# A change to a kernel

A Trainium2 kernel in Tile. Each change is traced through the code before it is run; then its result is given, and at the end why.

## The inputs

From the reference program:

~~~python
D_MODEL = 1024
BATCH = 1
SEQ = 1024
DEPTH = 1
GRID_W = 64
CTX_LEN = 256
D_FOURIER = 256
FOURIER_GROUPS = 4
D_CONV = 256
CONV_WIDTH = 31
N_NA_HEADS = 8
NA_HEAD_DIM = 64
D_NA = N_NA_HEADS * NA_HEAD_DIM
WIN_ROWS = 8
WIN_COLS = 16
QKV_START = D_FOURIER + 2 * D_CONV
KV_START = QKV_START + D_NA
D_IN = QKV_START + 3 * D_NA
D_MIX = D_FOURIER + D_CONV + D_NA
D_FF = 4 * D_MODEL
N_MOD = 6
RMS_EPS = 1e-6
LN_EPS = 1e-5
kernel_name = "hymba_style_fourier_conformer_natten_dit"
_drawn_inputs = setup_inputs
def setup_inputs(seed: int = 0) -> dict:
    key = jax.random.key(seed)
    ks = jax.random.split(key, 24)
    def nrm(k, shape, scale):
        return jax.random.normal(k, shape, jnp.float32) * scale
    return {
        "x": nrm(ks[0], (BATCH, SEQ, D_MODEL), 1.0),
        "c": nrm(ks[1], (BATCH, D_MODEL), 1.0),
        "ctx": nrm(ks[2], (BATCH, CTX_LEN, D_MODEL), 1.0),
        "c_ctx": nrm(ks[3], (D_MODEL,), 1.0),
        "ada_w": nrm(ks[4], (DEPTH, D_MODEL, N_MOD * D_MODEL), D_MODEL ** -0.5),
        "ada_b": nrm(ks[5], (DEPTH, N_MOD * D_MODEL), 0.02),
        "norm1_g": 1.0 + nrm(ks[6], (DEPTH, D_MODEL), 0.05),
        "norm2_g": 1.0 + nrm(ks[7], (DEPTH, D_MODEL), 0.05),
        "w_in": nrm(ks[8], (DEPTH, D_MODEL, D_IN), D_MODEL ** -0.5),
        "w_fourier": nrm(ks[9], (DEPTH, D_FOURIER, D_FOURIER), D_FOURIER ** -0.5),
        "conv_dw_w": nrm(ks[10], (DEPTH, CONV_WIDTH, D_CONV), CONV_WIDTH ** -0.5),
        "conv_dw_b": nrm(ks[11], (DEPTH, D_CONV), 0.02),
        "conv_norm_g": 1.0 + nrm(ks[12], (DEPTH, D_CONV), 0.05),
        "conv_norm_b": nrm(ks[13], (DEPTH, D_CONV), 0.02),
        "conv_pw_w": nrm(ks[14], (DEPTH, D_CONV, D_CONV), D_CONV ** -0.5),
        "conv_pw_b": nrm(ks[15], (DEPTH, D_CONV), 0.02),
        "na_rpb": nrm(ks[16], (DEPTH, N_NA_HEADS, 2 * WIN_ROWS - 1, 2 * WIN_COLS - 1), 0.1),
        "w_out": nrm(ks[17], (DEPTH, D_MIX, D_MODEL), D_MIX ** -0.5),
        "mlp_w1": nrm(ks[18], (DEPTH, D_MODEL, D_FF), D_MODEL ** -0.5),
        "mlp_w2": nrm(ks[19], (DEPTH, D_FF, D_MODEL), D_FF ** -0.5),
        "final_norm_g": 1.0 + nrm(ks[20], (D_MODEL,), 0.05),
    }
def setup_inputs(seed=0):
    import zlib
    import numpy as np
    out = dict(_drawn_inputs(seed))
    spreads = {}
    factors = {'norm1_g': 3.158,
     'conv_dw_b': 8.0,
     'conv_norm_g': 5.448,
     'conv_norm_b': 27.729,
     'conv_pw_b': 21.424,
     'na_rpb': 8.0}
    for name, (base, spread) in spreads.items():
        noise = np.random.default_rng([zlib.crc32(name.encode()), seed]).standard_normal(out[name].shape)
        drawn = base * np.exp(spread * noise) if base else spread * noise
        out[name] = __import__('jax').numpy.asarray(drawn.astype(out[name].dtype))
    for name, factor in factors.items():
        out[name] = (out[name] * factor).astype(out[name].dtype)
    return out
~~~

## The kernel

This version passes the check below. Parts that the changes do not touch are left out, as marked.

~~~python
from contextlib import ExitStack
import numpy as np
import concourse.bass as bass
import concourse.tile as tile
from concourse import mybir
from concourse.masks import make_identity
F32 = mybir.dt.float32
F32R = mybir.dt.float32r
BF16 = mybir.dt.bfloat16
AF = mybir.ActivationFunctionType
ALU = mybir.AluOpType
AX = mybir.AxisListType
P = 128
D = 1024
NCB = 8
BIG = 1.0e30
RMS_EPS = 1e-6
LN_EPS = 1e-5
C_CC, C_AB, C_NG, C_DW, C_CV = 0, 16, 64, 80, 142
C_END = 150
def f(ap):
    return ap.bitcast(F32)
class Trunk:
    def __init__(self, ctx, tc, I, out, dbg=None):
        self.tc, self.nc, self.I, self.out = tc, tc.nc, I, out
        self.dbg = dbg or {}
        ep = ctx.enter_context
        self.cp = ep(tc.tile_pool(name="cp", bufs=1))
        self.up = ep(tc.tile_pool(name="up", bufs=20))
        self.p5 = ep(tc.tile_pool(name="p5", bufs=5))
        self.p2 = ep(tc.tile_pool(name="p2", bufs=7))
        self.sp = ep(tc.tile_pool(name="sp", bufs=8))
        self.ps2 = ep(tc.tile_pool(name="ps2", bufs=2, space=bass.MemoryType.PSUM))
        self.ps1 = ep(tc.tile_pool(name="ps1", bufs=2, space=bass.MemoryType.PSUM))
        self.bg = []
    def unit(self, shape, dtype, name):
        return self.up.tile(shape, dtype, tag="u", name=name)
    def t5(self, shape, dtype, name):
        return self.p5.tile(shape, dtype, tag="t5", name=name)
    def t2(self, shape, dtype, name):
        return self.p2.tile(shape, dtype, tag="t2", name=name)
    def s1(self, w, name):
        return self.sp.tile([P, w], F32, tag="s1", name=name, bufs=14)
    def big(self, name):
        return self.ps2.tile([P, 1024], F32, tag="S", name=name)
    def bank(self, name, tag="A"):
        return self.ps1.tile([P, 512], F32, tag=tag, name=name)
    def bankx(self, name):
        self.nb = getattr(self, "nb", 0) + 1
        return self.bank(name, "AO"[self.nb % 2])
    def step(self, budget):
        while self.bg and budget > 0:
            try:
                budget -= next(self.bg[0])
            except StopIteration:
                self.bg.pop(0)
    def drain(self, gen=None):
        while self.bg and (gen is None or gen in self.bg):
            try:
                next(self.bg[0])
            except StopIteration:
                self.bg.pop(0)
    def dump(self, name, ap):
        if name in self.dbg:
            self.nc.sync.dma_start(self.dbg[name], ap)
    def mm3(self, out, lh, ll, rh, rl, start, stop):
        mm = self.nc.tensor.matmul
        mm(out, lh, rh, start=start, stop=False)
        mm(out, lh, rl, start=False, stop=False)
        mm(out, ll, rh, start=False, stop=stop)
    def load_raw(self, src, name):
        raw = self.t5([P, 1024], F32, "raw_" + name)
        self.nc.sync.dma_start(raw, src)
        return raw
    def split(self, raw, name, eng=None):
        u = self.unit([P, 2, 1024], F32R, "w_" + name)
        self.nc.scalar.copy(u[:, 0], raw)
        (eng or self.nc.vector).tensor_sub(u[:, 1], raw, f(u[:, 0]))
        return u
    def load_split(self, src, name):
        return self.split(self.load_raw(src, name), name)
    def rstd(self, ssq, n, eps, name):
        nc = self.nc
        r = self.s1(2, name)
        nc.gpsimd.tensor_scalar(r[:, 0:1], ssq, 1.0 / n, eps, op0=ALU.mult, op1=ALU.add)
        nc.gpsimd.tensor_tensor(r[:, 1:2], r[:, 0:1], self.mhalf, op=ALU.pow)
        return r[:, 1:2]
    def ssq(self, x, name):
        junk = self.t2([P, 1024], BF16, "junk_" + name)
        s = self.s1(1, "ssq_" + name)
        self.nc.scalar.activation(junk, x, AF.Square, accum_out=s)
        return s
    def consts(self):
        nc, I, cp = self.nc, self.I, self.cp
        self.cv = cp.tile([P, C_END], F32, name="cv")
        nc.sync.dma_start(self.cv, I["cv"])
        self.ident = cp.tile([P, P], F32, name="ident")
        make_identity(nc, self.ident)
        self.mhalf = cp.tile([P, 1], F32, name="mhalf")
        nc.gpsimd.memset(self.mhalf, -0.5)
        self.ones = cp.tile([P, P], F32, name="ones")
        nc.gpsimd.memset(self.ones, 1.0)
        cv = self.cv
        self.cc = cp.tile([P, 8, 2], F32, name="cc")
        nc.scalar.activation(self.cc.rearrange("p a b -> p (a b)"), cv[:, C_CC:C_CC + 16], AF.Silu)
        self.ab = cv[:, C_AB:C_AB + 48].rearrange("p (j m) -> p j m", m=8)
        self.ng = cv[:, C_NG:C_NG + 16].rearrange("p (j m) -> p j m", m=8)
        self.dw = cv[:, C_DW:C_DW + 62].rearrange("p (t w) -> p t w", w=31)
        self.cvec = cv[:, C_CV:C_CV + 8].rearrange("p (t w) -> p t w", w=4)
        self.ab1 = cp.tile([P, 2, 8], F32, name="ab1")
        nc.vector.tensor_scalar_add(self.ab1[:, 0], self.ab[:, 1], 1.0)
        nc.vector.tensor_scalar_add(self.ab1[:, 1], self.ab[:, 4], 1.0)
        self.G1 = cp.tile([P, 2, 8], F32, name="G1")
        self.SH1 = cp.tile([P, 2, 8], F32, name="SH1")
        self.modc = cp.tile([P, 4, 8], F32, name="modc")
        self.ucol = cp.tile([P, 2, 2], F32, name="ucol")
        self.ufc = cp.tile([P, 2, 2], F32, name="ufc")
    def load_ada(self, s, small):
        nc = self.nc
        if small:
            raws = [self.t5([P, 1024], F32, f"ada{s}_{r}") for r in range(4)]
        else:
            us = [self.unit([P, 2, 1024], F32, f"ada{s}_{r}") for r in range(2)]
            raws = [us[r // 2][:, r % 2] for r in range(4)]
        for r in range(4):
            nc.sync.dma_start(raws[r], self.I["ada_a"][s, r])
        return raws
    def mods_acc(self, acc, raws, r, v):
        eng = self.nc.vector
        for a in range(2):
            c = self.cc[:, 2 * r + a, v:v + 1]
            src = raws[r][:, a * 512:(a + 1) * 512]
            if r == 0 and a == 0:
                eng.tensor_scalar_mul(acc, src, c)
            else:
                eng.scalar_tensor_tensor(acc, src, c, acc, op0=ALU.mult, op1=ALU.add)
    def mods_col(self, s, v, acc):
        self.mods_set(s, v, self.mods_mm(s, v, acc))
    def mods_mm(self, s, v, acc):
        pc = self.bank(f"mc{s}_{v}", "O")
        for c in range(4):
            self.nc.tensor.matmul(pc[:, c:c + 1], acc[:, c * P:(c + 1) * P], self.ones[:, 0:1], start=True, stop=True)
        return pc
    def mods_set(self, s, v, pc):
        nc = self.nc
        m = slice(2 * s, 2 * s + 2)
        nc.vector.tensor_add(self.G1[:, v, m], pc[:, 2:4], self.ab1[:, 0, m])
        nc.vector.tensor_add(self.SH1[:, v, m], pc[:, 0:2], self.ab[:, 0, m])
        nc.vector.tensor_mul(self.G1[:, v, m], self.G1[:, v, m], self.ng[:, 0, m])
    def mods_sum(self, s, v, raws, rs=(0, 1, 2, 3), acc=None):
        if acc is None:
            acc = self.t2([P, 512], F32, f"ma{s}_{v}")
        for r in rs:
            self.mods_acc(acc, raws, r, v)
        return acc
    def norm_evac(self, hi, lo, ps, G, SH, n, name, eng=None):
        nc = self.nc
        t = self.t2([P, n], F32, "ne_" + name)
        nc.scalar.activation(hi, ps, AF.Identity, scale=G, bias=SH)
        nc.vector.tensor_scalar(t, ps, G, SH, op0=ALU.mult, op1=ALU.add)
        (eng or nc.vector).tensor_sub(lo, t, f(hi))
    def norm1(self, pieces):
        nc, I = self.nc, self.I
        self.hn = [None] * 8
        xu = [self.unit([P, 2, 1024], F32, f"x{i}") for i in range(4)]
        def load_x(h):
            for i in range(4 * h, 4 * h + 4):
                nc.sync.dma_start(xu[i // 2][:, i % 2], I["xp"][i])
        def norm_x(lo, hi):
            for i in range(lo, hi):
                xi = xu[i // 2][:, i % 2]
                r = self.rstd(self.ssq(xi, f"x{i}"), D, RMS_EPS, f"rx{i}")
                if i < 6:
                    nc.vector.tensor_scalar_mul(xi, xi, r)
                else:
                    late.append((xi, r))
        def tr(m, h, tag):
            tp = self.bank(f"tp{m}_{h}", tag)
            for q in range(4):
                i = 4 * h + q
                nc.tensor.transpose(tp[:, q * P:(q + 1) * P], xu[i // 2][:, i % 2, m * P:(m + 1) * P], self.ident)
            tps[m, h] = tp
        def ev(m, h, t_eng=None, s_eng=None):
# ... lines 184 to 186 left out
            u = self.hn[m]
            sl = slice(h * 512, h * 512 + 512)
            g, sh = self.G1[:, 0, m:m + 1], self.SH1[:, 0, m:m + 1]
            t = self.t2([P, 512], F32, f"ne{m}_{h}")
            nc.scalar.activation(u[:, 0, sl], tp, AF.Identity, scale=g, bias=sh)
            if t_eng is None:
                nc.scalar.activation(t, tp, AF.Identity, scale=g, bias=sh)
            else:
                t_eng.tensor_scalar(t, tp, g, sh, op0=ALU.mult, op1=ALU.add)
            (s_eng or nc.gpsimd).tensor_sub(u[:, 1, sl], t, f(u[:, 0, sl]))
        def mms(m, h):
            sl = slice(h * 512, h * 512 + 512)
            ws_ = slice(m * P, (m + 1) * P)
            u, mm = self.hn[m], nc.tensor.matmul
            pairs = list(zip(accs, ws))
            for group in ([pairs[:1], pairs[1:]] if (m, h) == (7, 1) else [pairs]):
                for acc, w in group:
                    mm(acc[:, sl], w[:, 0, ws_], u[:, 0, sl], start=(m == 0), stop=False)
                    mm(acc[:, sl], w[:, 1, ws_], u[:, 0, sl], start=False, stop=False)
                for acc, w in group:
                    mm(acc[:, sl], w[:, 0, ws_], u[:, 1, sl], start=False, stop=(m == 7))
        tps, late = {}, []
        load_x(0)
        ada = [self.load_ada(0, False)]
        wr = [self.load_raw(s, f"p{k}") for k, s in enumerate(pieces)]
        load_x(1)
        ada += [self.load_ada(s, False) for s in (1, 2)]
        accs = [self.big(f"acc{k}") for k in range(len(pieces))]
        dve = nc.vector
        norm_x(0, 4)
        tr(0, 0, "A"), tr(1, 0, "A")
        acc = self.mods_sum(0, 0, ada[0])
        ws = [self.split(wr[0], "p0")]
        self.mods_col(0, 0, acc)
        ws.append(self.split(wr[1], "p1", nc.gpsimd))
        ada.append(self.load_ada(3, True))
        ev(0, 0, None, dve), ev(1, 0, dve, dve)
        mms(0, 0), mms(1, 0)
        norm_x(4, 8)
        for xi, r in late:
            nc.scalar.activation(xi, xi, AF.Copy, scale=r)
        tr(2, 0, "A"), tr(3, 0, "A"), tr(0, 1, "O"), tr(1, 1, "O")
        acc = self.mods_sum(1, 0, ada[1])
# ... lines 230 to 232 left out
        acc = self.mods_sum(2, 0, ada[2], (0,))
        self.mods_set(1, 0, pc)
        mms(1, 1)
        tr(2, 1, "O"), tr(3, 1, "O")
# ... lines 237 to 239 left out
        for s in (1, 2, 3):
            m, n = 2 * s, 2 * s + 2
            mms(m, 0), mms(m + 1, 0)
            if s < 3:
                tr(n, 0, "A"), tr(n + 1, 0, "A")
                pc = self.mods_mm(s + 1, 0, acc)
                if s < 2:
                    acc = self.mods_sum(s + 2, 0, ada[s + 2], (0,))
                self.mods_set(s + 1, 0, pc)
                if s < 2:
                    self.mods_sum(s + 2, 0, ada[s + 2], (1, 2, 3), acc)
                else:
                    nc.scalar.activation(self.s1(1, "sg"), self.mhalf, AF.Sigmoid)
                e = (dve, dve) if s == 2 else (None, None)
                ev(n, 0, *e), ev(n + 1, 0)
# ... lines 255 to 259 left out
    def ctx_mods(self, s):
        nc = self.nc
        if s == 0:
            self.cacc = []
        raws = self.load_ada(s, False)
        for r in range(4):
            for a in range(2):
                src = raws[r][:, a * 512:(a + 1) * 512]
                nc.scalar.activation(src, src, AF.Copy, scale=self.cc[:, 2 * r + a, 1:2])
        add = nc.gpsimd.tensor_add
        add(raws[0], raws[0], raws[1])
        add(raws[2], raws[2], raws[3])
        add(raws[0], raws[0], raws[2])
        acc = self.t2([P, 512], F32, f"mx{s}")
        add(acc, raws[0][:, 0:512], raws[0][:, 512:1024])
        self.cacc.append(acc)
    def norm_ctx_rows(self):
        nc, I = self.nc, self.I
        self.xc = xc = self.unit([P, 2, 1024], F32, "xc")
        for i in range(2):
            nc.sync.dma_start(xc[:, i], I["ctxp"][i])
            r = self.rstd(self.ssq(xc[:, i], f"c{i}"), D, RMS_EPS, f"rc{i}")
            nc.scalar.activation(xc[:, i], xc[:, i], AF.Copy, scale=r)
        self.hc = [self.unit([P, 4, 2, 256], F32R, f"hc{g}") for g in range(2)]
    def norm_ctx(self, m2):
        nc = self.nc
        tp = self.bankx(f"tpc{m2}")
        for a in range(2):
            for i in range(2):
                nc.tensor.transpose(tp[:, (2 * a + i) * P:(2 * a + i + 1) * P],
                                    self.xc[:, i, (2 * m2 + a) * P:(2 * m2 + a + 1) * P], self.ident)
        t = self.t2([P, 2, 256], F32, f"nc{m2}")
        m = 2 * m2
        u = self.hc[m // 4][:, m % 4:m % 4 + 2]
        for a in range(2):
            g, sh = self.G1[:, 1, m + a:m + a + 1], self.SH1[:, 1, m + a:m + a + 1]
            nc.scalar.activation(u[:, a, 0], tp[:, a * 256:(a + 1) * 256], AF.Identity, scale=g, bias=sh)
            nc.scalar.activation(t[:, a], tp[:, a * 256:(a + 1) * 256], AF.Identity, scale=g, bias=sh)
        nc.gpsimd.tensor_sub(u[:, :, 1], t, f(u[:, :, 0]))
    def gemv_acc(self, j, acc, wide):
        nc = self.nc
        for kt in range(8):
            if not wide:
                raw = self.t5([P, 1024], F32, f"gr{j}_{kt}")
            else:
                if kt % 2 == 0:
# ... lines 306 to 311 left out
            else:
                nc.vector.scalar_tensor_tensor(acc, raw, c, acc, op0=ALU.mult, op1=ALU.add)
            yield 1.2
    def gemv(self, j, wide=False):
        nc = self.nc
        acc = self.t5([P, 1024], F32, f"ga{j}")
        yield from self.gemv_acc(j, acc, wide)
        ps = self.bank(f"gp{j}")
        for m in range(8):
            nc.tensor.matmul(ps[:, m:m + 1], acc[:, m * P:(m + 1) * P], self.ones[:, 0:1], start=True, stop=True)
        if j == 2:
            nc.vector.tensor_add(self.modc[:, j], ps[:, 0:8], self.ab1[:, 1])
# ... lines 324 to 327 left out
    def gemv_row(self, j, wide):
        nc = self.nc
        acc = self.gacc[j] = [self.t2([P, 512], F32, f"gh{j}_{h}") for h in range(2)]
        for kt in range(8):
            if not wide:
                raw = self.t5([P, 1024], F32, f"gr{j}_{kt}")
            else:
                if kt % 2 == 0:
# ... lines 336 to 339 left out
            for h in range(2):
# ... lines 341 to 343 left out
                else:
                    nc.vector.scalar_tensor_tensor(acc[h], src, c, acc[h], op0=ALU.mult, op1=ALU.add)
            yield 1
    def gate_bcast(self, j, dst):
        nc = self.nc
        for h, acc in enumerate(self.gacc.pop(j)):
            br = self.t2([P, 512], F32, f"gb{j}_{h}")
            nc.sync.dma_start(br, self.I["gbias"][j % 2, h].partition_broadcast(P))
            ps = self.bankx(f"gs{j}_{h}")
            nc.tensor.matmul(ps, self.ones, acc, start=True, stop=True)
            nc.vector.tensor_add(dst[h], br, ps)
    def proj(self, w, name, ctx=False):
        lat = self.big("pj_" + name)
        for kt in range(8):
            wh, wl = w[:, 0, kt * P:(kt + 1) * P], w[:, 1, kt * P:(kt + 1) * P]
            hn = self.hn[kt]
            for h in range(2):
                sl = slice(h * 512, h * 512 + 512)
                self.mm3(lat[:, sl], wh, wl, hn[:, 0, sl], hn[:, 1, sl], kt == 0, kt == 7)
        if not ctx:
            return lat
        pc = self.bank("pc_" + name)
        for kt in range(8):
            wh, wl = w[:, 0, kt * P:(kt + 1) * P], w[:, 1, kt * P:(kt + 1) * P]
            hc = self.hc[kt // 4]
            self.mm3(pc[:, 0:256], wh, wl, hc[:, kt % 4, 0], hc[:, kt % 4, 1], kt == 0, kt == 7)
        return lat, pc
    def proj_v(self, wv):
        nc = self.nc
        self.V = [self.unit([P, 4, 512], F32, f"V{g}") for g in range(2)]
        self.kvc = self.unit([P, 2048], F32, "kvc")
        for i in range(10):
            ps = self.bankx(f"pv{i}")
            for kt in range(8):
                if i < 8:
                    a = self.hn[kt]
                    ah, al = a[:, 0, i * P:(i + 1) * P], a[:, 1, i * P:(i + 1) * P]
                else:
                    a = self.hc[kt // 4]
                    ah, al = a[:, kt % 4, 0, (i - 8) * P:(i - 7) * P], a[:, kt % 4, 1, (i - 8) * P:(i - 7) * P]
                w = wv[kt // 2]
                o = (kt % 2) * 512
                self.mm3(ps, ah, al, w[:, 0, o:o + 512], w[:, 1, o:o + 512], kt == 0, kt == 7)
            dst = self.V[i // 4][:, i % 4] if i < 8 else self.kvc[:, 1024 + (i - 8) * 512:1024 + (i - 7) * 512]
            nc.scalar.copy(dst, ps)
            if 2 <= i < 6:
                with self.tc.high_priority():
                    self.mods_col(i - 2, 1, self.cacc[i - 2])
            if 4 <= i < 8:
                self.norm_ctx(i - 4)
            self.step(4.0)
    @staticmethod
    def nat(ap, lo=0):
        return ap.rearrange("p (r c j) -> p c r j", c=8, j=8)
    @staticmethod
    def att(ap):
        return ap.rearrange("p (c r j) -> p c r j", r=16, j=8)
    def glu(self, t, gate, a_acc):
        nc = self.nc
        nc.vector.tensor_mul(self.nat(self.cvv[:, t]), self.att(a_acc), self.att(gate))
    def gate(self, t, acc):
        nc = self.nc
        g = self.t5([P, 1024], F32, f"gate{t}")
        nc.scalar.activation(g, acc, AF.Sigmoid)
        return g
    def conv_taps(self):
        nc = self.nc
        self.cva = self.unit([P, 2, 1024], F32, "cva")
        for t in range(2):
            v, a = self.cvv[:, t], self.cva[:, t]
            nc.vector.tensor_scalar(a, v, self.dw[:, t, 15:16], self.cvec[:, t, 0:1], op0=ALU.mult, op1=ALU.add)
            yield 0.8
            for w in range(31):
                s = w - 15
                if s == 0:
                    continue
                o0, o1 = max(0, -s), 1024 - max(0, s)
                nc.vector.scalar_tensor_tensor(a[:, o0:o1], v[:, o0 + s:o1 + s], self.dw[:, t, w:w + 1], a[:, o0:o1],
                                               op0=ALU.mult, op1=ALU.add)
                yield 1.2
    def conv_ln(self):
        nc = self.nc
        yn = self.unit([P, 8, 256], F32, "yn")
        for i in range(8):
            ps = self.bankx(f"cl{i}")
            for t in range(2):
                nc.tensor.transpose(ps[:, t * P:(t + 1) * P], self.cva[:, t, i * P:(i + 1) * P], self.ident)
            st = self.s1(6, f"st{i}")
            mv = self.s1(2, f"mv{i}")
            nc.vector.bn_stats(st, ps[:, 0:256])
            nc.vector.bn_aggr(mv, st)
            r = self.rstd(mv[:, 1:2], 1.0, LN_EPS, f"rl{i}")
            nc.vector.tensor_scalar(yn[:, i], ps[:, 0:256], mv[:, 0:1], r, op0=ALU.subtract, op1=ALU.mult)
            yield 1
        self.csl = self.unit([P, 2, 1024], F32, "csl")
        for t in range(2):
            for h in range(2):
                ps = self.bankx(f"cb{t}{h}")
                for q in range(4):
                    nc.tensor.transpose(ps[:, q * P:(q + 1) * P], yn[:, 4 * h + q, t * P:(t + 1) * P], self.ident)
                dst = self.csl[:, t].rearrange("p (c r j) -> p r c j", r=16, j=8)[:, 8 * h:8 * h + 8]
                nc.scalar.activation(dst, ps.rearrange("p (r c j) -> p r c j", c=8, j=8), AF.Silu,
                                     scale=self.cvec[:, t, 1:2], bias=self.cvec[:, t, 2:3])
                yield 1
    def mixdst(self, kt, h):
        key = (kt // 2, h)
        if key not in self.mix:
            self.mix[key] = self.unit([P, 2, 2, 512], F32R, f"mx{key[0]}_{h}")
        u = self.mix[key]
        return u[:, kt % 2, 0], u[:, kt % 2, 1]
    def conv_pw(self):
        nc = self.nc
        pw = self.pw
        for o in range(2):
            for h in range(2):
                ps = self.bankx(f"cp{o}{h}")
                for t in range(2):
                    nc.tensor.matmul(ps, pw[:, t, o * P:(o + 1) * P], self.csl[:, t, h * 512:(h + 1) * 512],
                                     start=(t == 0), stop=(t == 1))
                hi, lo = self.mixdst(2 + o, h)
                b = self.cvec[:, o, 3:4]
                nc.scalar.activation(hi, ps, AF.Identity, bias=b)
                nc.vector.scalar_tensor_tensor(lo, ps, b, f(hi), op0=ALU.add, op1=ALU.subtract)
                yield 1
    def four_fold(self, t, acc):
# ... lines 469 to 472 left out
        u = self.uf[:, t]
        nc.scalar.copy(self.nat(u), self.att(acc))
        pm = self.t5([P, 2, 513], F32, f"pm{t}")
        nc.vector.memset(pm[:, :, 512:513], 0.0)
        nc.vector.tensor_add(pm[:, 0, 0:512], u[:, 0:512], u[:, 512:1024])
# ... lines 478 to 480 left out
        def fold(c, s, x, n, sign):
            lo, rev = x[:, 0:n], x[:, n + 1:2 * n + 1][:, ::-1]
            ops = (ALU.add, ALU.subtract)
            nc.vector.tensor_tensor(eo[:, c:c + n], lo, rev, op=ops[sign])
            nc.vector.tensor_tensor(eo[:, s:s + n], lo, rev, op=ops[1 - sign])
            if sign:
                nc.vector.tensor_copy(eo[:, s:s + 1], x[:, n:n + 1])
        fold(256, 768, od, 256, 1)
        q = self.t2([P, 2, 257], F32, f"pq{t}")
        nc.vector.memset(q[:, :, 256:257], 0.0)
        nc.vector.tensor_add(q[:, 0, 0:256], ev[:, 0:256], ev[:, 256:512])
# ... lines 492 to 494 left out
        nc.vector.tensor_copy(self.ucol[:, t, 0:1], q[:, 0, 128:129])
        es = self.s1(2, f"evod{t}")
        nc.vector.reduce_sum(es, q[:, 0, 0:256].rearrange("p (k two) -> p two k", two=2), axis=AX.X)
        nc.vector.tensor_sub(self.ucol[:, t, 1:2], es[:, 0:1], es[:, 1:2])
    def four_tabs(self):
        self.tabs = []
        for ch in range(3):
            tb = self.t2([P, 512], F32, f"tab{ch}")
            self.nc.sync.dma_start(tb, self.I["tab"][ch])
            self.tabs.append(tb)
    def fourier(self):
        nc, I = self.nc, self.I
        dft = self.t2([P, 2, P], F32, "dft")
        nc.sync.dma_start(dft, I["dft"])
        wf = self.t2([P, 2, 256], F32, "wf")
        nc.sync.dma_start(wf, I["wf"])
        yield 1
        W = []
        for s in range(2):
            ps = self.bankx(f"fw{s}")
            for t in range(2):
                nc.tensor.matmul(ps[:, t * 256:(t + 1) * 256], dft[:, s], wf[:, t], start=True, stop=True)
            w = self.t2([P, 2, 256], F32, f"W{s}")
            nc.scalar.copy(w.rearrange("p a b -> p (a b)"), ps)
            W.append(w)
        yield 1
        self.ec = self.unit([P, 4, 512], F32, "ec")
        ps = self.bank("fc")
        for o in range(2):
            for t in range(2):
                nc.tensor.matmul(ps[:, 2 * o:2 * o + 2], W[0][:, t, o * P:(o + 1) * P], self.ucol[:, t],
                                 start=(t == 0), stop=(t == 1))
        nc.vector.tensor_scalar_mul(self.ufc.rearrange("p a b -> p (a b)"), ps[:, 0:4], 1.0 / 256.0)
        for c in range(4):
            ps = self.bankx(f"fd{c}")
            for ch in range(2):
                for t in range(2):
                    nc.tensor.matmul(ps[:, ch * 256:(ch + 1) * 256], self.eo[:, t, (2 * c + ch) * P:(2 * c + ch + 1) * P],
                                     W[c // 2][:, t], start=(t == 0), stop=(t == 1))
            nc.scalar.copy(self.ec[:, c], ps)
            yield 1
        alt = self.t2([P, 128], F32, "alt")
        nc.sync.dma_start(alt, I["alt"])
        self.ft = []
        ec, tabs = self.ec, self.tabs
        for o in range(2):
            A, B = self.bank(f"fA{o}", "A"), self.bank(f"fB{o}", "O")
            def w(c, ch):
                return ec[:, c, ch * 256 + o * P:ch * 256 + (o + 1) * P]
            for s, dst in ((0, A), (1, B)):
                for par in range(2):
                    cs = slice(par * P, (par + 1) * P)
                    nc.tensor.matmul(dst[:, cs], w(2 * s, par), tabs[2][:, s * 256 + par * P:s * 256 + (par + 1) * P],
                                     start=True, stop=True)
                for ch in range(2):
                    nc.tensor.matmul(dst[:, 256:512], w(2 * s + 1, ch), tabs[ch][:, s * 256:(s + 1) * 256],
                                     start=(ch == 0), stop=(ch == 1))
            yield 1
            ft = self.t5([P, 1024], F32, f"ft{o}")
            self.ft.append(ft)
            T = self.t2([P, 512], F32, f"fT{o}")
            T2 = self.t2([P, 516], F32, f"fT2{o}")
            nc.vector.scalar_tensor_tensor(T[:, 0:P], alt, self.ufc[:, o, 0:1], A[:, 0:P], op0=ALU.mult, op1=ALU.add)
            nc.scalar.copy(T[:, P:512], A[:, P:512])
            rev = ft.rearrange("p (c r j) -> p r c j", r=16, j=8)
            for sl, l0, st in ((slice(0, P), 0, 4), (slice(P, 256), 2, 4), (slice(256, 512), 1, 2)):
                v = dict(c=8, a=8 // st)
                dst = ft.rearrange("p (c r a s) -> p s r c a", r=16, a=8 // st, s=st)[:, l0, 0:8]
                nc.vector.tensor_sub(dst, T[:, sl].rearrange("p (r c a) -> p r c a", **v),
                                     B[:, sl].rearrange("p (r c a) -> p r c a", **v))
                nc.vector.tensor_add(T2[:, 0:512].rearrange("p (m s) -> p s m", s=st)[:, l0], T[:, sl], B[:, sl])
            nc.vector.tensor_copy(T2[:, 512:513], self.ufc[:, o, 1:2])
            nc.vector.tensor_copy(rev[:, 8:16], T2[:, 1:513][:, ::-1].rearrange("p (r c j) -> p r c j", c=8, j=8))
            yield 1
        for o in range(2):
            for h in range(2):
                hi, lo = self.mixdst(o, h)
                src = self.ft[o][:, h * 512:(h + 1) * 512]
                nc.scalar.copy(hi, src)
                nc.gpsimd.tensor_sub(lo, src, f(hi))
                yield 1
    def load_masks(self):
        nc = self.nc
        self.mask = self.cp.tile([P, 2, 384], BF16, name="mask")
        for j in range(2):
            mr = self.t2([P, 384], F32, f"mraw{j}")
            nc.sync.dma_start(mr, self.I["mask"][j])
            nc.gpsimd.tensor_copy(self.mask[:, j], mr)
    def tables(self, h):
        nc = self.nc
        F = self.I["rpb"]
        ft = self.t2([P, 496], F32, f"F{h}")
        nc.sync.dma_start(ft, bass.AP(F.tensor, F.offset + 992 * h, [[31, 16], [1, 8], [1, 496]]))
        ut = self.t5([P, 1280], F32, f"ut{h}")
        nc.gpsimd.memset(ut.rearrange("p (a b) -> p a b", b=640)[:, :, 0:256], 0.0)
        v = ft[:, :]
        rev = bass.AP(v.tensor, v.offset + 15 * 31 + 23, [list(v.ap[0]), [-8, 3], [-31, 16], [-1, 8]])
        for j, o in ((0, 256), (1, 896)):
            (nc.gpsimd if h > 1 else nc.vector).tensor_tensor(ut[:, o:o + 384].rearrange("p (d a b) -> p d a b", a=16, b=8),
                                    self.mask[:, j].rearrange("p (d a b) -> p d a b", a=16, b=8), rev, op=ALU.subtract)
        return ut
    def att_s(self, p, cb, h, st):
        nc = self.nc
        qa, ka, kb, uts = st["pair"][p]
        rows = slice(64 * h, 64 * h + 64)
        S = self.big(f"S{p}_{cb}_{h}")
        c0, c1 = max(0, cb - 1), min(7, cb + 1)
        nl = (c1 - c0 + 1) * P
        lo, co = (256, 512) if cb == 0 else (512, 256)
        ks = slice(c0 * P, c0 * P + nl)
        qs = slice(cb * P, (cb + 1) * P)
        mm = nc.tensor.matmul
        mm(S[:, co:co + 256], qa[:, h, qs], kb[:, 1024 + 256 * h:1280 + 256 * h], start=True, stop=False)
        mm(S[:, lo:lo + nl], qa[:, h, qs], ka[:, h, ks], start=True, stop=False)
        mm(S[:, co:co + 256], qa[rows, h, qs], kb[rows, 1536:1792], start=False, stop=True)
        mm(S[:, lo:lo + nl], qa[rows, h, qs], kb[rows, ks], start=False, stop=True)
        n = nl + 256
        uo = 384 if cb == 0 else (0 if cb == 7 else 640)
        pt = self.t2([P, 640], F32, f"P{p}_{cb}_{h}")
        mz = st["z"][(p, cb)]
        nm = self.s1(1, f"nm{p}_{cb}_{h}")
        nc.vector.tensor_tensor_reduce(out=pt[:, 0:n], in0=S[:, 256:256 + n], in1=uts[h][:, uo:uo + n], scale=1.0,
                                       scalar=3.0e38, op0=ALU.add, op1=ALU.min, accum_out=nm)
        nc.scalar.activation(pt[:, 0:n], pt[:, 0:n], AF.Exp, scale=-1.0, bias=nm, accum_out=mz[:, h:h + 1])
        loc = [(c, (lo - 256) // P + c - c0) for c in range(c0, c1 + 1)]
        cx = [(8 + c, (co - 256) // P + c) for c in range(2)]
        st["P"][(p, cb, h)] = (pt, sorted(loc + cx, key=lambda z: z[1]))
    def att_t(self, p, cb, h, st):
        nc = self.nc
        pt, ch = st["P"].pop((p, cb, h))
        n = len(ch)
        sb = self.t2([P, 640], F32, f"PT{p}_{cb}_{h}")
        n0 = 3 if n == 5 else 2
        for part, (a, b) in enumerate(((0, n0), (n0, n))):
            ps = self.bank(f"pt{p}_{cb}_{h}_{part}", "A")
            for i in range(a, b):
                nc.tensor.transpose(ps[:, (i - a) * P:(i - a + 1) * P], pt[:, i * P:(i + 1) * P], self.ident)
            w = (b - a) * P
            if part == 0:
                nc.scalar.copy(sb[:, a * P:b * P], ps[:, 0:w])
            else:
                nc.vector.tensor_copy(sb[:, a * P:b * P], ps[:, 0:w])
        st["T"][(p, cb, h)] = (sb, ch)
    def att_pv(self, p, cb, h, st):
# ... lines 639 to 642 left out
        O = st["O"][(p, cb)]
        fo = p * P + h * 64
        for n, (c, i) in enumerate(ch):
            if c < 8:
                v = self.V[c // 4][:, c % 4, fo:fo + 64]
            else:
                v = self.kvc[:, 1024 + (c - 8) * 512 + fo:1024 + (c - 8) * 512 + fo + 64]
            nc.tensor.matmul(O[:, h * 64:h * 64 + 64], sb[:, i * P:(i + 1) * P], v, start=(n == 0),
                             stop=(n == len(ch) - 1))
        if h == 1:
            mz = st["z"].pop((p, cb))
            nc.vector.reciprocal(mz, mz)
            os = self.sp.tile([P, P], F32, tag="os", name=f"os{p}_{cb}", bufs=2)
            nc.vector.tensor_tensor(os.rearrange("p (h d) -> p h d", h=2),
                                    O[:, 0:P].rearrange("p (h d) -> p h d", h=2),
                                    mz.unsqueeze(2).to_broadcast([P, 2, 64]), op=ALU.mult)
            st["os"][(p, cb)] = os
    def att_o(self, p, cb, st):
        nc = self.nc
        O, os = st["O"].pop((p, cb)), st["os"].pop((p, cb))
        nc.tensor.transpose(O[:, 128:256], os, self.ident)
        hi, lo = self.mixdst(4 + p, cb // 4)
        c = (cb % 4) * P
        nc.scalar.copy(hi[:, c:c + P], O[:, 128:256])
        nc.vector.tensor_sub(lo[:, c:c + P], O[:, 128:256], f(hi[:, c:c + P]))
    def prep(self, p, st):
# ... lines 669 to 675 left out
        st["pair"][p] = (qa, ka, kb, uts)
        a, b = slice(0, 64), slice(64, 128)
        for h, (x, y) in enumerate(((a, b), (b, a))):
            nc.scalar.copy(qa[x, h], q[x])
            yield 1
            (nc.gpsimd if p else nc.vector).tensor_sub(qa[y, h], q[x], f(qa[x, h]))
            yield 1
            nc.scalar.copy(ka[x, h], k[x])
            yield 1
            nc.vector.tensor_copy(ka[y, h], f(ka[x, h]))
            yield 1
            nc.gpsimd.tensor_sub(kb[x, 0:1024], k[x], f(ka[x, h]))
            yield 1
            kah = kb[:, 1024 + 256 * h:1280 + 256 * h]
            nc.scalar.copy(kah[x], kc[x])
            nc.vector.tensor_copy(kah[y], f(kah[x]))
            nc.vector.tensor_sub(kb[x, 1536:1792], kc[x], f(kah[x]))
# ... lines 693 to 695 left out
    def attention(self, hook):
# ... lines 697 to 702 left out
        for i in range(n + 3):
            if i < n:
                p, cb = seq[i]
                if cb == 0 and p < 3:
                    gen = self.prep(p + 1, st)
                st["z"][(p, cb)] = self.s1(2, f"z{p}_{cb}")
            for h in range(2):
                if 0 <= i - 1 < n:
# ... lines 711 to 726 left out
    def wout_piece(self, kt, eng=None):
        nc = self.nc
        raw = self.t5([P, 1024], F32, f"wor{kt}")
        nc.sync.dma_start(raw, self.I["wo"][kt])
        return self.split(raw, f"wo{kt}", eng)
    def w_out(self):
# ... lines 733 to 736 left out
        def mm(acc, i, kt):
            u = self.mix[(kt // 2, i // 4)]
            c = slice((i % 4) * P, (i % 4 + 1) * P)
            for hh in range(2):
                sl = slice(hh * 512, hh * 512 + 512)
                self.mm3(acc[:, sl], u[:, kt % 2, 0, c], u[:, kt % 2, 1, c], wo[kt][:, 0, sl], wo[kt][:, 1, sl],
                         kt == 0, kt == 7)
        def fin(acc, i):
            xr = self.t5([P, 1024], F32, f"xr{i}")
            nc.sync.dma_start(xr, self.I["xp"][i])
            if i % 2 == 0:
                self.h[i // 2] = self.unit([P, 2, 1024], F32, f"h{i}")
            hi = self.h[i // 2][:, i % 2]
            for hh in range(2):
                sl = slice(hh * 512, hh * 512 + 512)
                nc.vector.tensor_mul(hi[:, sl], acc[:, sl], self.g1b[hh])
            nc.vector.tensor_add(hi, hi, xr)
        accs = [self.big(f"wa{i}") for i in range(2)]
        for kt in range(8):
# ... lines 756 to 759 left out
            if kt == 2:
                self.g1b = [self.t2([P, 512], F32, f"g1b{h}") for h in range(2)]
                self.gate_bcast(0, self.g1b)
        g2 = self.gemv_row(3, False)
        for i in range(2):
            fin(accs[i], i)
# ... lines 766 to 783 left out
    def pre1(self, j):
        if j < 32:
            self.w1[j] = self.load_split(self.I["w1"][j], f"w1_{j}")
    def norm2_tok(self, i):
        hi = self.h[i // 2][:, i % 2]
        r = self.rstd(self.ssq(hi, f"h{i}"), D, RMS_EPS, f"rh{i}")
        hr = self.t5([P, 1024], F32, f"hr{i}")
        self.nc.vector.tensor_scalar_mul(hr, hi, r)
        self.hr[i] = hr
    def norm2_t(self, half, ms):
        nc = self.nc
        for m in ms:
            key = (half, m // 2)
            if m % 2 == 0:
                self.hn2[key] = self.unit([P, 2, 2, 512], F32R, f"h2_{half}_{m // 2}")
            u = self.hn2[key]
            tp = self.bankx(f"t2{half}_{m}")
            for q in range(4):
                nc.tensor.transpose(tp[:, q * P:(q + 1) * P], self.hr[4 * half + q][:, m * P:(m + 1) * P], self.ident)
            self.norm_evac(u[:, m % 2, 0], u[:, m % 2, 1], tp, self.modc[:, 2, m:m + 1], self.modc[:, 1, m:m + 1],
                           512, f"h{half}_{m}", nc.gpsimd if m % 2 else None)
    def pre2(self, j):
        nc = self.nc
        raw = self.t5([P, 1024], F32, f"w2r{j}")
        nc.sync.dma_start(raw, self.I["w2"][j])
        nc.gpsimd.tensor_mul(raw, raw, self.g2b)
        self.w2[j] = self.split(raw, f"w2_{j}")
    def m1_half(self, acc, w, h):
        sl = slice(h * 512, h * 512 + 512)
        for kt in range(8):
            u = self.hn2[(h, kt // 2)]
            self.mm3(acc[:, sl], w[:, 0, kt * P:(kt + 1) * P], w[:, 1, kt * P:(kt + 1) * P],
                     u[:, kt % 2, 0], u[:, kt % 2, 1], kt == 0, kt == 7)
    def m1_evac(self, acc, j):
        nc = self.nc
        u = self.unit([P, 2, 1024], F32R, f"hm{j}")
        r = self.t5([P, 1024], F32, f"rl{j}")
        nc.scalar.activation(r, acc, AF.Relu)
        nc.vector.tensor_mul(r, r, r)
        nc.scalar.copy(u[:, 0], r)
        nc.vector.tensor_sub(u[:, 1], r, f(u[:, 0]))
        return u
    def m2_mm(self, ps, i, hh, j, start, stop):
        c, sl = slice(i * P, (i + 1) * P), slice(hh * 512, hh * 512 + 512)
        u, w = self.hm[j], self.w2[j]
        self.mm3(ps, u[:, 0, c], u[:, 1, c], w[:, 0, sl], w[:, 1, sl], start, stop)
    def m2_add(self, ps, i, hh):
        h = self.h[i // 2][:, i % 2, hh * 512:hh * 512 + 512]
        self.nc.vector.tensor_add(h, h, ps)
    def m2_block(self, js):
        for i in range(8):
            for hh in range(2):
                ps = self.bankx(f"m2_{i}_{hh}")
                for j in js:
                    self.m2_mm(ps, i, hh, j, j == js[0], j == js[-1])
                self.m2_add(ps, i, hh)
        for j in js:
            self.hm.pop(j), self.w2.pop(j)
    def m2_last(self, js):
        ahead = {}
        for i in range(2):
            for hh in range(2):
                ps = ahead[i, hh] = self.bankx(f"m2_{i}_{hh}")
                for j in js[:-1]:
                    self.m2_mm(ps, i, hh, j, j == js[0], False)
        for i in range(8):
            s = self.s1(2, f"ssf{i}")
            for hh in range(2):
                if (i, hh) in ahead:
                    ps = ahead[i, hh]
                else:
                    ps = self.bankx(f"m2_{i}_{hh}")
                    for j in js[:-1]:
                        self.m2_mm(ps, i, hh, j, j == js[0], False)
                self.m2_mm(ps, i, hh, js[-1], False, True)
                self.m2_add(ps, i, hh)
                self.final_ssq(i, hh, s)
            self.final_out(i, s)
    def final_ssq(self, i, hh, s):
        nc = self.nc
        h = self.h[i // 2][:, i % 2, hh * 512:hh * 512 + 512]
        junk = self.t2([P, 512], BF16, f"junk_f{i}_{hh}")
        nc.scalar.activation(junk, h, AF.Square, accum_out=s[:, hh:hh + 1])
        if hh == 0:
            nc.gpsimd.tensor_scalar(s[:, 0:1], s[:, 0:1], 1.0 / D, RMS_EPS, op0=ALU.mult, op1=ALU.add)
    def final_out(self, i, s):
        nc = self.nc
        r = self.s1(2, f"rf{i}")
        nc.gpsimd.tensor_scalar(r[:, 0:1], s[:, 1:2], 1.0 / D, s[:, 0:1], op0=ALU.mult, op1=ALU.add)
        nc.gpsimd.tensor_tensor(r[:, 1:2], r[:, 0:1], self.mhalf, op=ALU.pow)
        h = self.h[i // 2][:, i % 2]
        for sl in ([slice(0, 1024)] if i < 7 else [slice(0, 512), slice(512, 1024)]):
            nc.vector.scalar_tensor_tensor(h[:, sl], h[:, sl], r[:, 1:2], self.fgb[:, sl], op0=ALU.mult, op1=ALU.mult)
            nc.sync.dma_start(self.out[i][:, sl], h[:, sl])
    def m1(self, j):
        acc = self.big(f"m1_{j}")
        for h in range(2):
            self.m1_half(acc, self.w1[j], h)
        self.w1.pop(j)
        self.hm[j] = self.m1_evac(acc, j)
# ... lines 884 to 960 left out
        def some(k):
            for _ in range(k):
                next(pr, None)
# ... lines 964 to 1028 left out
def build(tc, I, out, dbg=None):
    with ExitStack() as ctx:
        with tc.manual_schedule(engines={mybir.EngineType.SP}):
            Trunk(ctx, tc, I, out, dbg).build()
def layout(x, c, ctx, c_ctx, ada_w, ada_b, norm1_g, norm2_g, w_in, w_fourier, conv_dw_w, conv_dw_b, conv_norm_g,
           conv_norm_b, conv_pw_w, conv_pw_b, na_rpb, w_out, mlp_w1, mlp_w2, final_norm_g):
    A = lambda a: np.asarray(a)
# ... lines 1036 to 1075 left out
    sn, s1 = np.sin(th), np.sin(t1)
# ... lines 1077 to 1080 left out
    o["alt"] = np.tile(np.array([1.0, -1.0], np.float32), (128, 64))
    return {k_: np.ascontiguousarray(v) for k_, v in o.items()}
def kernel(**inputs):
# ... lines 1084 to 1087 left out
    I = {k[3:]: nc.dram_tensor(k, a.shape, mybir.dt.from_np(a.dtype), kind="ExternalInput").ap()
         for k, a in arrays.items()}
    out = nc.dram_tensor("out_0", (8, 128, 1024), F32, kind="ExternalOutput").ap()
# ... lines 1091 to 1096 left out
~~~

## The check

Each version is built for the chip and then run in the instruction-level simulator with its race detector on. The run must end, and the outputs must be finite and agree with the reference within bounds. A version can fail by a data race, a semaphore race, a deadlock, NaN or inf, wrong values, a read of memory that it has not written, or a refusal by the build. The simulator fills memory that was never written with NaN and refuses most reads of bytes that still belong to an earlier tile. Tile gives a tile its slot at its first write; tiles of one tag take their slots in the order in which the code first writes them, while other ready work may be reordered; a deadlock over slots is found when the kernel is built.

## Change 1, to the kernel above

~~~diff
--- before.py
+++ after.py
@@ -98,8 +98,9 @@
         make_identity(nc, self.ident)
         self.mhalf = cp.tile([P, 1], F32, name="mhalf")
         nc.gpsimd.memset(self.mhalf, -0.5)
-        self.ones = cp.tile([P, P], F32, name="ones")
-        nc.gpsimd.memset(self.ones, 1.0)
+        self.onesr = cp.tile([P, P], F32R, name="onesr")
+        nc.gpsimd.memset(self.onesr, 1.0)
+        self.ones = f(self.onesr[:, :])
         cv = self.cv
         self.cc = cp.tile([P, 8, 2], F32, name="cc")
         nc.scalar.activation(self.cc.rearrange("p a b -> p (a b)"), cv[:, C_CC:C_CC + 16], AF.Silu)
@@ -134,6 +135,19 @@
                 eng.tensor_scalar_mul(acc, src, c)
             else:
                 eng.scalar_tensor_tensor(acc, src, c, acc, op0=ALU.mult, op1=ALU.add)
+    def colsum(self, dst, acc, name):
+        nc = self.nc
+        u = self.t5([P, 2, 512], F32R, "cs_" + name)
+        nc.scalar.copy(u[:, 0], acc)
+        nc.gpsimd.tensor_sub(u[:, 1], acc, f(u[:, 0]))
+        ps = self.bankx("cs_" + name)
+        nc.tensor.matmul(ps, self.onesr, u[:, 0], start=True, stop=False)
+        nc.tensor.matmul(ps, self.onesr, u[:, 1], start=False, stop=True)
+        junk = self.t2([P, 512], F32, "cj_" + name)
+        for c in range(4):
+            sl = slice(c * P, (c + 1) * P)
+            nc.vector.tensor_tensor_reduce(out=junk[:, sl], in0=ps[:, sl], in1=self.ident, scale=1.0, scalar=0.0,
+                                           op0=ALU.mult, op1=ALU.add, accum_out=dst[:, c:c + 1])
     def mods_col(self, s, v, acc):
         self.mods_set(s, v, self.mods_mm(s, v, acc))
     def mods_mm(self, s, v, acc):
@@ -388,7 +402,9 @@
             nc.scalar.copy(dst, ps)
             if 2 <= i < 6:
                 with self.tc.high_priority():
-                    self.mods_col(i - 2, 1, self.cacc[i - 2])
+                    cs = self.s1(4, f"cs{i}")
+                    self.colsum(cs, self.cacc[i - 2], f"m{i}")
+                    self.mods_set(i - 2, 1, cs)
             if 4 <= i < 8:
                 self.norm_ctx(i - 4)
             self.step(4.0)
~~~

### Trace

1. The diff, in order.
 - `consts`: `self.ones` (F32, [128,128], pool `cp`) becomes `self.onesr` (F32R, same shape), filled by the GpSimd memset. `self.ones` becomes an F32 bitcast access pattern of it.
 - New `colsum`: one `t5` tile `u` [128,2,512] F32R, one PSUM bank from `bankx`, one `t2` tile `junk` [128,512] F32, and four reduces into `dst[:, c:c+1]`.
 - `proj_v`: for i = 2..5, `mods_col(i - 2, 1, ...)` becomes an `s1` tile `cs` [128,4], `colsum`, and `mods_set(i - 2, 1, cs)`.

2. Who writes the bytes of `self.ones` now? `nc.gpsimd.memset(self.onesr, 1.0)` covers all 128 columns. `f(ap)` is `ap.bitcast(F32)`, with four bytes per element on both sides, so offsets do not move. Its remaining readers are `self.ones[:, 0:1]` in `mods_mm` and `gemv`, and the full `self.ones` in `gate_bcast`. Slicing an access pattern gives the same columns. The value 1.0 is exact in any reduced mantissa, so these readers get what they had before.

3. Is an F32R memset output legal? GpSimd already writes F32R elsewhere: `nc.gpsimd.tensor_sub(u[:, :, 1], t, f(u[:, :, 0]))` in `norm_ctx`. That is a different instruction, and the Trainium skill does not say which dtypes memset accepts. No printed line refutes the memset, so it stays a build risk of moderate size.

4. Operands of the two new matmuls. Stationary `self.onesr` is [128,128] F32R, and moving `u[:, 0]` and `u[:, 1]` are [128,512] F32R. The output is [128,512] F32, which is 2048 bytes, exactly one bank. Both operands are F32R, as in `mm3`. `u[:, 0]` is written by `nc.scalar.copy` with an F32R output and `u[:, 1]` by the GpSimd subtract, so both are produced as F32R. The bank's accumulation flags are `start=True, stop=False`, then `start=False, stop=True`. The PSUM page of the Trainium skill has the first matmul clear the written bits over its bank and the next one add where they are set. The second covers the same 512 columns, so it adds everywhere.

5. Arithmetic. `ps[m, n]` = sum over k of 1.0 · acc[k, n], identical on all 128 rows m. For c = 0, `junk` = `ps[:, 0:128]` times the identity. Row p keeps only n = p, so the sum gives `dst[p, 0]` = column sum of acc at p. For c = 3, row p keeps n = 384 + p. The old `pc[:, c]` was acc[:, 128c:128c+128] transposed times ones, whose row p is the column sum at 128c + p. The two agree, orientation included. The hi and lo parts restore nearly all of acc's mantissa, so the rounding is far below that of one F32R pass.

6. Does the reduce start from the right value? In `att_s` the passing call uses `scalar=3.0e38` with `op1=ALU.min`, so the scalar is the starting value of the fold. Here it is 0.0 with `add`, the neutral value. The masked entries are finite times 0, hence 0, provided `ps` is finite. Step 4 shows every column is written, so no NaN enters.

7. Engine rules of the reduce. It has one PSUM tensor input (`ps`) and one SBUF tensor input (`self.ident`), within the limit of one PSUM tensor input for a VectorE instruction. Output and accumulator lie in SBUF, and all operands start at partition 0. GpSimd reads only `acc` and `u` in SBUF and never `ps`.

8. `mods_set(s, v, cs)` reads `pc[:, 2:4]` and `pc[:, 0:2]`. `cs` is four wide and columns 0..3 are written for c = 0..3 before `mods_set`. At i = 2 this sets G1 columns 0:2 of v = 1, at i = 5 columns 6:8. `norm_ctx(0)` at i = 4 reads columns 0 and 1, set at i = 2; `norm_ctx(3)` at i = 7 reads 6 and 7, set at i = 5. The reduces and `tensor_add` share VectorE, and the same-engine read after write through `cs` needs a wait. The tile is tracked, so Tile places it.

9. PSUM slots. Formerly `mods_mm` took tag "O"; now `bankx` takes the next of A and O, shifting the parity of later `bankx` calls. Could two live banks starve each other? At i = 2, `pv2` takes one tag and is copied to `self.V` before the new bank is asked for; `cs_m2` takes the other and is freed after its four reduces. Each tag has two slots, so a third tile waits only for a copy or a reduce already ahead of it. No printed bank is held across these trips.

10. `t2` slots, seven in all. Before i = 2 the four `mx{s}` tiles in `cacc` are live. `junk` at i = 2 is first written after the matmuls, which follow both reads of `cacc[0]`. That slot can then be released, so even with the other three full, one comes free. At i = 5 the last `cacc[3]` is released the same way before its `junk`. What the hidden lines hold beside these is not visible, but each trip frees one slot before asking for one, so the demand does not rise.

11. `t5` slots, five in all. `u` is 2·512·4 = 4096 bytes, the size of the existing [128,1024] F32 tiles, so the slot does not grow. `u` is released by its own two matmuls, which wait on nothing later in the code. `gemv` may hold `ga{j}` through several steps plus a rotating raw; each raw is freed by its VectorE accumulate. For a cycle, all five slots would have to be held by tiles freed only after `u`, and the printed lines show none such. Callers of `proj_v` and the set of background generators are left out.

12. `high_priority` and names. Raised priority cannot write `u` before its producer's data exists, and first writes within a tag keep code order. The name "cs_m2" appears on both a `t5` tile and a PSUM tile; the passing code already gives `rl0` to an `s1` tile in `conv_ln` and a `t5` tile in `m1_evac`, so a shared name across pools is accepted. `s1` gains four short-lived tiles of 14 slots, each dead after its `mods_set`.

13. Weighing. Values, coverage and engine rules close on printed lines. The riskiest new access is the pair of F32R matmuls reading `self.onesr`, closed by the full-width memset; whether the build takes an F32R memset is the main open point, with a `t5` slot cycle through unseen holders behind it. The forecast is a pass.

Verdict before the run: it passes the check (chance of passing: 72 in 100).

### Result

The version was refused by the build.

~~~text
AssertionError: memset: ap has dtype dt.float32r, which MEMSET cannot write (the compiler back end fails NEFF generation with NCC_IXCG864, an ISA check); memset a float32 bitcast of the access pattern instead, ap.bitcast(dt.float32), which fills it with the constant's float32 bits (a float32r matmul truncates the low 12 mantissa bits of whatever the tile holds)
  line 1108, in kernel: build(tc, I, out)
  line 1048, in build: Trunk(ctx, tc, I, out, dbg).build()
  line 936, in build: self.consts()
  line 102, in consts: nc.gpsimd.memset(self.onesr, 1.0)
~~~

## Trying a fix

Step 3 named this fault as a build risk: `nc.gpsimd.memset(self.onesr, 1.0)`, line 102 in `consts`, has a `dt.float32r` output, which MEMSET cannot write. The repair must fill the same bytes through a float32 bitcast; `self.ones` already is that view, so it need only be built first.

~~~diff
--- before.py
+++ after.py
@@ -100,6 +100,6 @@
         nc.gpsimd.memset(self.mhalf, -0.5)
         self.onesr = cp.tile([P, P], F32R, name="onesr")
-        nc.gpsimd.memset(self.onesr, 1.0)
         self.ones = f(self.onesr[:, :])
+        nc.gpsimd.memset(self.ones, 1.0)
         cv = self.cv
         self.cc = cp.tile([P, 8, 2], F32, name="cc")
~~~

The memset now writes float32 through a view of all 128 columns, the form that the message recommends. The bits of 1.0 have a zero mantissa, so truncating the low 12 bits for the F32R matmuls changes nothing. The patch adds no tile. The first refusal could have hidden a fault in `colsum`, such as a `t5` slot cycle through left-out holders, but the printed lines show none, so a pass is likely. Chance of passing: 83 in 100.

The patched version passed the check.

The run confirms that a float32 fill of the F32R tile builds, and that `colsum` with its F32R matmuls and diagonal reduces then passes; the patched version was not run on a chip. The patch cures the fault for the check, adds no wait and gives up no part of the change. The `t5` slot cycle that the forecast feared did not appear. No other printed memset needs mending.

## Why change 1 failed

The rule that decides the case comes from the message: MEMSET cannot write an access pattern of dtype float32r. That other instructions write float32r does not make such a memset legal. A bitcast changes the type that the instruction names, not the bytes that it fills. Before the change `self.ones` was an F32 tile, so its memset had a legal output.

On a chip. The build refuses this version, so no program exists and nothing reaches a chip.

The trace in hindsight. Step 3 went wrong in its weighing. It asked the right question, "Is an F32R memset output legal?", then left it at "No printed line refutes the memset, so it stays a build risk of moderate size." The absence of a refuting line was treated as weak evidence for a pass, and the legal F32R output of `tensor_sub` in `norm_ctx` was set beside it, although the step itself noted that this is a different instruction.

The printed code gave a hint, not a proof: every printed memset before the change (`self.mhalf`, the old `self.ones`, `pm`, `q`, `ut`) goes to an F32 tile, while the printed writes to F32R tiles are copies, activations and arithmetic.

Step 13 calls the F32R matmuls "closed by the full-width memset", which is the refused line itself. Steps 4 to 8 on the matmuls, the diagonal reduce and `mods_set` fit the patched version, which keeps those lines and passed; step 11's possible `t5` cycle did not occur in its build.

To carry over. When a change retypes a tile to float32r, check each instruction that writes it for that output dtype: MEMSET cannot write float32r, even where subtracts and ScalarE copies can, but can go through a float32 bitcast.
